# A change to a kernel

A Trainium2 kernel in Tile. Each change is traced through the code before it is run; then its result is given, and at the end why.

## The inputs

From the reference program:

~~~python
D_MODEL = 2048
BATCH = 1
SEQ = 256
DEPTH = 2
HEAD_DIM = 128
FOX_HEADS = 8
FOX_WIDTH = FOX_HEADS * HEAD_DIM
DSA_HEADS = 8
DSA_KV_HEADS = 2
DSA_WIDTH = DSA_HEADS * HEAD_DIM
DSA_KV_WIDTH = DSA_KV_HEADS * HEAD_DIM
IDX_HEADS = 16
IDX_DIM = 64
TOPK_MAX = 256
SSD_HEADS = 32
SSD_HEAD_DIM = 64
SSD_WIDTH = SSD_HEADS * SSD_HEAD_DIM
SSD_GROUPS = 4
SSD_STATE = 128
SSD_CHUNK = 128
CONV_WIDTH = 4
CONV_CH = SSD_WIDTH + 2 * SSD_GROUPS * SSD_STATE
N_BRANCH = 3
Q_BLOCK = 128
ROPE_THETA = 500000.0
ROPE_FRACTION = 4
EPS = 1e-6
SPLIT_SIZES = (
    FOX_WIDTH, FOX_WIDTH, FOX_WIDTH, FOX_HEADS, FOX_WIDTH,
    DSA_WIDTH, DSA_KV_WIDTH, DSA_KV_WIDTH,
    IDX_HEADS * IDX_DIM, IDX_DIM, IDX_HEADS, DSA_WIDTH,
    SSD_WIDTH, CONV_CH, SSD_HEADS,
    N_BRANCH * D_MODEL,
)
N_IN = sum(SPLIT_SIZES)
F32 = jnp.float32
DEPTH_2 = 1
LRU_WIDTH = D_MODEL
LRU_BLOCKS = 16
LRU_BLOCK_DIM = LRU_WIDTH // LRU_BLOCKS
LRU_C = 8.0
CONV_LEFT = 2
N_HEADS = 16
N_KV_HEADS = 4
def setup_inputs(seed=0):
    out = dict(first_inputs(seed))
    for name, value in second_inputs(seed + 1).items():
        if name != "x":
            out[name + "_2"] = value
    return out
def setup_inputs(seed=0):
    import zlib
    import numpy as np
    out = dict(_drawn_inputs(seed))
    spreads = {}
    factors = {'norm_w': 5.233,
     'b_ada': 2.821,
     'fox_q_norm': 8.0,
     'fox_k_norm': 8.0,
     'dsa_q_norm': 8.0,
     'dsa_k_norm': 8.0,
     'conv_b': 8.0,
     'd_skip': 23.384,
     'ssd_norm': 6.535,
     'b_merge': 8.0,
     'norm_pre_w_2': 2.691,
     'lru_b_r_2': 64.0,
     'lru_b_i_2': 64.0,
     'attn_sink_2': 64.0,
     'norm_post_w_2': 26.745,
     'conv_b_2': 6.787}
    for name, (base, spread) in spreads.items():
        noise = np.random.default_rng([zlib.crc32(name.encode()), seed]).standard_normal(out[name].shape)
        drawn = base * np.exp(spread * noise) if base else spread * noise
        out[name] = __import__('jax').numpy.asarray(drawn.astype(out[name].dtype))
    for name, factor in factors.items():
        out[name] = (out[name] * factor).astype(out[name].dtype)
    return out
~~~

## The kernel

This version passes the check below. Parts that the changes do not touch are left out, as marked.

~~~python
import math
from contextlib import ExitStack
import numpy as np
import concourse.bass as bass
import concourse.tile as tile
from concourse import mybir
F32 = mybir.dt.float32
F32R = mybir.dt.float32r
I32 = mybir.dt.int32
AF = mybir.ActivationFunctionType
OP = mybir.AluOpType
AX = mybir.AxisListType
PSUM = bass.MemoryType.PSUM
DRAM = bass.MemoryType.DRAM
T = 256
D = 2048
KT = D // 128
EPS = 1e-6
NEG = -1e30
USED = -3e38
HD = 128
QK = HD ** -0.5
IDX_SCALE = (64 ** -0.5) * (16 ** -0.5)
THETA = 500000.0
CHUNKS = (4,) * 4
R_EVERY = 6
NARROW = {(2,'gl')}
NARROW_TAGS = (("out", 15), ("out2", 15))
M_LEAD = 6
DENSITY = {(): 0.2, ("fq",): 0.7, ("fk",): 0.7, ("fv",): 0.7, ("fg",): 0.7, ("mg", 2): 0.4, ("o", 2): 0.4,
           ("mg", 1): 0.5, ("o", 1): 0.5, ("mg", 0): 0.6, ("o", 0): 0.6}
FQ, FK, FV, FF, FG = 0, 1024, 2048, 3072, 3080
DQ, DK, DV, IQ, IK, IW, DG = 4104, 5128, 5384, 5640, 6664, 6728, 6744
SZ, SXBC, SDT, MG = 7768, 9816, 12888, 12920
UL2, GL2, Q2, K2, V2, GA2, ML2, MA2 = 0, 2048, 4096, 6144, 6656, 7168, 9216, 11264
def cols(*spans):
    return list(spans)
def f_item(tag, l, src, spans, kt=KT, row0=0):
    return dict(kind="F", tag=tag, l=l, src=src, spans=spans, kt=kt, row0=row0, ng=kt // 8)
def t_item(tag, l, src, spans):
    return dict(kind="T", tag=tag, l=l, src=src, spans=spans, kt=KT, row0=0, ng=KT // 2)
def g_item(items):
    return dict(kind="G", tag=("head",), l=items[0]["l"], items=items, ng=KT // 2)
def h_item(items, k):
    return dict(kind="H", tag=("held",), l=items[0]["l"], items=items, k=k, ng=1)
def c_item(items, k0, kc):
    return dict(kind="C", tag=("chunk",), l=items[0]["l"], items=items, k0=k0, kc=kc, ng=1)
def a_item(l, n):
    return dict(kind="A", tag=("ada", n), l=l, src="w_ada", n=n, ng=2)
def span(c0, n):
    return f_span(c0, n)
def f_span(c0, n):
    return [(c0, c0 + n)]
def spread(items, extra, lo, hi):
    out = list(items[:lo])
    body = items[lo:hi]
    e = 0
    for i, it in enumerate(body):
        out.append(it)
        want = (i + 1) * len(extra) // len(body)
        out.extend(extra[e:want])
        e = want
    out.extend(items[hi:])
    return out
def spread_by(items, extra, weight):
    out, e, done = [], 0, 0.0
    total = sum(weight(f) for f in items)
    for f in items:
        out.append(f)
        done += weight(f)
        want = int(done * len(extra) / total + 1e-6)
        out.extend(extra[e:want])
        e = want
    return out + extra[e:]
def plan():
    out = []
    for l in range(2):
        w = "w_in"
        it = []
        misc = f_item(("misc",), l, w, [(IK, IK + 64), (SDT, SDT + 32), (IW, IW + 16), (FF, FF + 8), (None, 8)])
        pairs = []
        for g in range(4):
            pairs.append((f_item(("bs", g), l, w, span(SXBC + 2048 + 128 * g, 128)),
                          f_item(("cs", g), l, w, span(SXBC + 2560 + 128 * g, 128))))
        for n in range(16):
            pairs.append((f_item(("xs", n), l, w, span(SXBC + 128 * n, 128)),
                          f_item(("sz", n), l, w, span(SZ + 128 * n, 128))))
        if l == 0:
            flat = [f for pr in pairs for f in pr]
            held, rest = [misc] + flat[0:7:2] + flat[1:6:2], flat[7:39]
            k0, before = 0, []
            for kc in CHUNKS:
                ada = [a_item(0, 16 * h + k) for k in range(k0, k0 + kc) for h in range(2)]
                out += spread(before, ada, 0, len(before) - 3) if before else ada
                n = 8 // kc
                before = [h_item(held, k) for k in range(k0, k0 + kc)]
                before += [c_item(rest[i:i + n], k0, kc) for i in range(0, 32, n)]
                k0 += kc
            out += before
            it.append(flat[39])
        else:
            it.append(g_item([misc, pairs[0][0], pairs[0][1], pairs[1][0]]))
            it.append(pairs[1][1])
            it += [f for pr in pairs[2:] for f in pr]
        for g in range(2):
            it.append(t_item(("iq", g), l, w, span(IQ + 512 * g, 512)))
        for g in range(2):
            it.append(t_item(("dq", g), l, w, span(DQ + 512 * g, 512)))
        it.append(t_item(("dkv",), l, w, [(DK, DK + 256), (DV, DV + 256)]))
        for n in range(8):
            it.append(f_item(("dg", n), l, w, span(DG + 128 * n, 128)))
        mg = [f_item(("mg", 2, n), l, w, span(MG + 4096 + 128 * n, 128)) for n in range(16)]
        lead = M_LEAD if l == 0 else 1
        it += mg[:lead]
        for n in range(16):
            it.append(f_item(("o", 2, n), l, "w_o_ssd", span(128 * n, 128)))
            it += mg[lead + n:lead + n + 1]
        for g in range(2):
            it.append(t_item(("fq", g), l, w, span(FQ + 512 * g, 512)))
        for g in range(2):
            it.append(t_item(("fk", g), l, w, span(FK + 512 * g, 512)))
        for g in range(2):
            it.append(t_item(("fv", g), l, w, span(FV + 512 * g, 512)))
        for n in range(8):
            it.append(f_item(("fg", n), l, w, span(FG + 128 * n, 128)))
        for b, src in ((1, "w_o_dsa"), (0, "w_o_fox")):
            for n in range(16):
                it.append(f_item(("mg", b, n), l, w, span(MG + 2048 * b + 128 * n, 128)))
                it.append(f_item(("o", b, n), l, src, span(128 * n, 128), kt=8))
        if l == 0:
            extra = [a_item(0, 32 + n) for n in range(16)] + [a_item(1, n) for n in range(48)]
            it = spread_by(it, extra, lambda f: f["ng"] * DENSITY.get(f["tag"][:2], DENSITY.get(f["tag"][:1], DENSITY[()])))
        for n in range(16):
            it.append(f_item(("out", n), l, "w_out", span(128 * n, 128)))
        out += it
    l, w = 2, "w_in_2"
    it = []
    u = [f_item(("ul", n), l, w, span(UL2 + 128 * n, 128)) for n in range(16)]
    it.append(g_item(u[:4]))
    q = [t_item(("q2", g), l, w, span(Q2 + 512 * g, 512)) for g in range(4)]
    q += [t_item(("k2",), l, w, span(K2, 512)), t_item(("v2",), l, w, span(V2, 512))]
    lru = [dict(kind="R", tag=("lru", n), l=l, n=n, ng=1) for n in range(16)]
    g2 = [f_item(("gl", n), l, w, span(GL2 + 128 * n, 128)) for n in range(16)]
    far = 0
    for f in u[4:] + g2 + q + [f_item(("ga", n), l, w, span(GA2 + 128 * n, 128)) for n in range(16)]:
        it.append(f)
        far += f["ng"]
        if far >= R_EVERY and lru:
            it.append(lru.pop(0))
            far = 0
    for b, src, c0 in ((0, "w_proj_a_2", ML2), (1, "w_proj_b_2", MA2)):
        for n in range(16):
            it.append(f_item(("m2", b, n), l, w, span(c0 + 128 * n, 128)))
            it.append(f_item(("o2", b, n), l, src, span(128 * n, 128)))
    for n in range(16):
        it.append(f_item(("out2", n), l, "w_out_2", span(128 * n, 128)))
    out += it
    return out
def _take(w, spans):
    parts = []
    for a, b in spans:
        parts.append(np.zeros((w.shape[0], b), w.dtype) if a is None else w[:, a:b])
    return parts[0] if len(parts) == 1 else np.concatenate(parts, axis=1)
def pack_weights(inputs, items):
    ng = sum(it["ng"] for it in items)
    out = np.empty((ng, 128, 1024), np.float32)
    j = 0
    def mat(it):
        w = inputs[it.get("src", "w_in")]
        return w[it["l"]] if it["l"] < 2 else w[0]
    for it in items:
        n, kind = it["ng"], it["kind"]
        dst = out[j:j + n]
        if kind == "F":
            w = _take(mat(it), it["spans"])
            dst.reshape(n, 128, 8, 128)[:] = w.reshape(n, 8, 128, 128).transpose(0, 2, 1, 3)
        elif kind == "T":
            w = _take(mat(it), it["spans"])
            dst.reshape(n, 128, 2, 512)[:] = w.reshape(n, 2, 128, 512).transpose(0, 2, 1, 3)
        elif kind == "G":
            for i, f in enumerate(it["items"]):
                w = _take(mat(f), f["spans"])
                dst.reshape(n, 128, 2, 4, 128)[:, :, :, i] = w.reshape(n, 2, 128, 128).transpose(0, 2, 1, 3)
        elif kind == "C":
            kc, m = it["kc"], len(it["items"])
            for i, f in enumerate(it["items"]):
                w = _take(mat(f), f["spans"])[128 * it["k0"]:128 * (it["k0"] + kc)]
                dst.reshape(128, m, kc, 128)[:, i] = w.reshape(kc, 128, 128).transpose(1, 0, 2)
        elif kind == "H":
            for i, f in enumerate(it["items"]):
                dst.reshape(128, 8, 128)[:, i] = _take(mat(f), f["spans"])[128 * it["k"]:128 * it["k"] + 128]
        elif kind == "A":
            w = mat(it)[:, 128 * it["n"]:128 * it["n"] + 128]
            dst[:] = w.reshape(2, 1024, 128).transpose(0, 2, 1)
        elif kind == "R":
            r, i = inputs["lru_w_r_2"][0], inputs["lru_w_i_2"][0]
            dst[:] = 0
            for q, w in enumerate((r[0], i[0], r[1], i[1])):
                dst.reshape(128, 8, 128)[:, q] = w[it["n"]]
        j += n
    return out
def _c(v):
    return np.ascontiguousarray(np.asarray(v)).reshape(-1, 128).T
LCOLS = dict(nw=16, bada=48, cw=96, cb=24, dsk=16, ssdn=16, bm=48, fqn=1, fkn=1, dqn=1, dkn=1)
LROWS = dict(dtb=32, bff=8, alog=32, dqr=32, dkr=32)
BCOLS = dict(nw=16, cw=64, cb=16, br=32, bi=32, lam=32, post=16)
CONST = dict(ident=128, tri=128, cmask=384, band=512, r2c=64, r2s=64, invf=24)
def offsets(d):
    o, out = 0, {}
    for k, n in d.items():
        out[k] = (o, o + n)
        o += n
    return out, o
def layer_cols(inputs, l):
    one = np.ones(32, np.float32)
    g = {k: inputs[k][l] for k in ("norm_w", "b_ada", "conv_w", "conv_b", "d_skip", "ssd_norm", "b_merge",
                                   "fox_q_norm", "fox_k_norm", "dsa_q_norm", "dsa_k_norm")}
    v = dict(nw=_c(g["norm_w"]), bada=_c(g["b_ada"]), cw=np.concatenate([_c(g["conv_w"][j]) for j in range(4)], 1),
             cb=_c(g["conv_b"]), dsk=_c(np.repeat(g["d_skip"], 64)), ssdn=_c(g["ssd_norm"]), bm=_c(g["b_merge"]),
             fqn=_c(g["fox_q_norm"]), fkn=_c(g["fox_k_norm"]),
             dqn=_c(np.concatenate([one, g["dsa_q_norm"][32:]])), dkn=_c(np.concatenate([one, g["dsa_k_norm"][32:]])))
    return np.concatenate([v[k] for k in LCOLS], 1)
def layer_rows(inputs, l):
    v = dict(dtb=inputs["dt_bias"][l], bff=inputs["b_fox_f"][l], alog=inputs["a_log"][l],
             dqr=inputs["dsa_q_norm"][l][:32], dkr=inputs["dsa_k_norm"][l][:32])
    return np.concatenate([v[k] for k in LROWS])
def block_cols(inputs):
    v = dict(nw=_c(inputs["norm_pre_w_2"][0]), cw=np.concatenate([_c(inputs["conv_w_2"][0][j]) for j in range(4)], 1),
             cb=_c(inputs["conv_b_2"][0]), br=_c(inputs["lru_b_r_2"][0]), bi=_c(inputs["lru_b_i_2"][0]),
             lam=_c(inputs["lru_lambda_2"][0]), post=_c(inputs["norm_post_w_2"][0]))
    return np.concatenate([v[k] for k in BCOLS], 1)
def constants():
    i = np.arange(128)
    f32 = np.float32
    tri = (i[:, None] <= i[None, :]).astype(f32)
    cm = np.zeros((128, 384), f32)
    cm[:, 0:128] = np.where(i[None, :] <= i[:, None], 0.0, NEG)
    cm[:, 256:384] = cm[:, 0:128]
    q = i[:, None, None] + 128 * np.arange(2)[None, :, None]
    band = np.where(np.abs(np.arange(T)[None, None, :] - q) <= 128, 0.0, NEG).astype(f32).reshape(128, 512)
    inv = (f32(THETA) ** (-np.arange(0, 32, 2, dtype=f32) / f32(32))).astype(f32)
    ang = (np.arange(T, dtype=f32)[:, None] * inv[None, :]).astype(f32)
    c, s = np.cos(ang).astype(f32), np.sin(ang).astype(f32)
    r2c = np.concatenate([c, c], 1).reshape(2, 128, 32).transpose(1, 0, 2).reshape(128, 64)
    r2s = np.concatenate([-s, s], 1).reshape(2, 128, 32).transpose(1, 0, 2).reshape(128, 64)
    i16 = (f32(THETA) ** (-np.arange(16, dtype=f32) / f32(16))).astype(f32)
    i8 = (f32(THETA) ** (-np.arange(8, dtype=f32) / f32(8))).astype(f32)
    invf = np.broadcast_to(np.concatenate([i16, i8]), (128, 24))
    v = dict(ident=np.eye(128, dtype=f32), tri=tri, cmask=cm, band=band,
             r2c=r2c, r2s=r2s, invf=invf)
    return np.ascontiguousarray(np.concatenate([v[k] for k in CONST], 1).astype(f32))
def host_arrays(inputs):
    inputs = {k: np.asarray(v) for k, v in inputs.items()}
    xT = np.ascontiguousarray(inputs["x"][0].T.reshape(KT, 128, T))
    return dict(
        ws=pack_weights(inputs, plan()),
        xT=xT,
        c=np.ascontiguousarray(inputs["c"].reshape(D)),
        pos=np.ascontiguousarray(inputs["positions"].reshape(T)),
        lcols=np.stack([layer_cols(inputs, l) for l in range(2)]),
        lrows=np.stack([layer_rows(inputs, l) for l in range(2)]),
        bcols=block_cols(inputs),
        sink=np.ascontiguousarray(inputs["attn_sink_2"].reshape(16)),
        consts=constants(),
    )
WAIT = "wait"
LEAD = 3
SLOT = 2.56
SLACK = 4.0
AHEAD = 5.0
BEHIND = 3.0
YIELDS = 1.0
MISC_WAIT = 2
RAW = 6
SPLIT = 4
class Side:
    def __init__(self, name, gen):
        self.name, self.gen, self.over, self.need = name, gen, False, ()
    def step(self):
        try:
            r = next(self.gen)
        except StopIteration:
            self.over = True
            return None
        self.need = () if r == WAIT else r or ()
        return r
def pipeline(stages, n, ready=None):
    ticks, t, last = [], 0, -1
    for ph, f, *bank in stages:
        if ph <= last:
            t += 1
        last = ph
        ticks.append((t, ph, f, bank))
    for now in range(n + t):
        while ready is not None and now < n and not ready(now):
            yield WAIT
        for group in ((0,), (1, 2)):
            work = [(f, now - tk, bank) for ph in group for tk, p, f, bank in reversed(ticks) if p == ph and 0 <= now - tk < n]
            yield tuple(b[i % len(b)] for _, i, bank in work for b in bank)
            for f, i, _ in work:
                f(i)
class Meter:
    def __init__(self, engine, issue, column):
        self.engine, self.issue, self.column, self.t = engine, issue, column, 0.0
    def __getattr__(self, name):
        f = getattr(self.engine, name)
        def call(*args, **kw):
            out = kw["out"] if "out" in kw else args[0]
            n = 1
            for d in out.shape[1:]:
                n *= d
            self.t += self.issue + n * self.column
            return f(*args, **kw)
        return call
class Kernel:
    def __init__(self, ctx, tc, ins, out, dbg=None):
        self.tc, self.nc, self.ins, self.out, self.dbg = tc, tc.nc, ins, out, dbg or {}
        nc = self.nc
        self.G, self.E = nc.gpsimd, nc.tensor
        self.V, self.S = Meter(nc.vector, 0.068, 1 / 960), Meter(nc.scalar, 0.1, 1 / 1200)
        self.clock = 0.0
        pool = lambda name, bufs, **kw: ctx.enter_context(tc.tile_pool(name=name, bufs=bufs, **kw))
        self.pc = pool("const", 1)
        self.pw = pool("weights", 1)
        self.pu = pool("u", 1)
        self.pk = pool("work", 1)
        self.ps = pool("psum", 1, space=PSUM)
        self.pd = pool("dram", 1, space=DRAM)
        self.sides, self.named, self.open, self.stepping = [], {}, {}, None
        self.pending, self.sums = [], {}
        self.chunk_at = {sum(CHUNKS[:i]): kc for i, kc in enumerate(CHUNKS)}
        self.count = self.drained = 0
    def k1(self, name, shape=(128, 256), dtype=F32):
        self.count += 1
        return self.pk.tile(list(shape), dtype, name=f"{name}_{self.count}", tag="k1", bufs=K1)
    def k2(self, name, shape=(128, 512), dtype=F32):
        self.count += 1
        return self.pk.tile(list(shape), dtype, name=f"{name}_{self.count}", tag="k2", bufs=K2B)
    def small(self, name, shape, dtype=F32, bufs=8):
        self.count += 1
        return self.pk.tile(list(shape), dtype, name=f"{name}_{self.count}", tag="small", bufs=bufs)
    def mm(self, n=512):
        self.count += 1
        return self.ps.tile([128, n], F32, name=f"mm_{self.count}", tag="mm", bufs=4)
    def bank(self, which, shape=(128, 512)):
        assert self.open.get(which) in (None, self.stepping), (which, self.open)
        if self.stepping:
            self.open[which] = self.stepping
        self.count += 1
        return self.ps.tile(list(shape), F32, name=f"{which}_{self.count}", tag=which, bufs=1)
    def close(self, which):
        del self.open[which]
    def const(self, name, shape, dtype=F32):
        return self.pc.tile(list(shape), dtype, name=name)
    def tap(self, name, ap):
        if name in self.dbg:
            self.nc.gpsimd.dma_start(self.dbg[name], ap)
    def side(self, name, gen):
        s = Side(name, gen)
        self.sides.append(s)
        self.named[name] = s
        return s
    def step(self, s):
        if any(self.open.get(b) not in (None, s) for b in s.need):
            return False
        self.stepping = s
        r = s.step()
        self.stepping = None
        if s.over:
            self.sides.remove(s)
        return r != WAIT
    def require(self, name):
        s = self.named[name]
        while not s.over:
            self.drained += 1
            if not self.step(s) and not any(self.step(o) for o in list(self.sides) if o is not s):
                raise RuntimeError(f"{name} waits for a later item")
    def run_sides(self):
        self.clock = max(self.clock, self.V.t - AHEAD, self.S.t - AHEAD)
        for e in (self.V, self.S):
            e.t = max(e.t, self.clock - SLACK)
        for i, s in enumerate(list(self.sides)):
            if max(self.V.t, self.S.t) < self.clock + BEHIND - i * YIELDS or s.name == "consts":
                self.step(s)
    def load(self, j):
        if j >= len(self.slots):
            return
        t = self.pw.tile([128, 1024], F32, name=f"raw_{j}", tag="raw", bufs=RAW)
        w = 512 if self.slots[j][0]["kind"] == "R" else 1024
        self.nc.sync.dma_start(t[:, 0:w], self.ins["ws"][j, :, 0:w])
        self.raw[j] = t
    def prep(self, j):
        if j >= len(self.slots):
            return
        it, gi = self.slots[j]
        raw = self.raw.pop(j)
        if it["kind"] == "A":
            self.ada_row(it, gi, raw)
        else:
            hi = self.pw.tile([128, 1024], F32R, name=f"hi_{j}", tag="hi", bufs=SPLIT)
            lo = self.pw.tile([128, 1024], F32R, name=f"lo_{j}", tag="lo", bufs=SPLIT)
            w = 512 if it["kind"] == "R" else 1024
            self.S.copy(hi[:, 0:w], raw[:, 0:w])
            self.V.tensor_sub(lo[:, 0:w], raw[:, 0:w], hi[:, 0:w])
            self.hl[j] = (hi, lo)
        self.load(j + RAW)
    def run(self):
        items = plan()
        self.slots = [(it, gi) for it in items for gi in range(it["ng"])]
        self.raw, self.hl = {}, {}
        self.setup()
        first = next(j for j, (it, gi) in enumerate(self.slots) if it["kind"] != "A")
        for j in range(first):
            self.prep(j)
        self.square_x()
        self.rstd = self.k1("rstd")
        self.S.copy(self.rstd, self.rstd_of_stat())
        self.chunk_input(0)
        ahead = first
        for j, (it, gi) in enumerate(self.slots):
            if it["kind"] == "A":
                continue
            self.flush()
            while len(self.hl) <= LEAD and ahead < len(self.slots):
                self.prep(ahead)
                ahead += 1
            if gi == 0:
                self.begin(it)
            self.products(it, gi, *self.hl.pop(j))
            self.clock += SLOT / 2 if it["kind"] == "R" else SLOT
            if gi == it["ng"] - 1:
                self.later(1, lambda it=it: self.done(it))
            self.run_sides()
        while self.pending:
            self.flush()
        self.finish()
        print("steps drained", self.drained)
    def later(self, n, f):
        self.pending.append([n, f])
    def flush(self):
        now, rest = [], []
        for e in self.pending:
            e[0] -= 1
            (now if e[0] <= 0 else rest).append(e)
        self.pending = rest
        for _, f in now:
            f()
    def begin(self, it):
        getattr(self, "need_" + it["kind"], lambda it: None)(it)
        kind = it["kind"]
        if kind == "H":
            if it["k"] == 0:
                self.held = [self.bank(w) for w in ("sA", "sB", "sC", "sD")]
            it["psum"] = self.held
        else:
            n = {"F": 1, "T": 2, "G": 4, "R": 2, "C": 4 // it.get("kc", 4)}[kind]
            it["psum"] = [self.mm(256 if (it["l"], it["tag"][0]) in NARROW or it["tag"] in NARROW_TAGS else 512) for _ in range(n)]
        it["cat"] = self.operand(it["l"], (it["items"][0] if kind in "GCH" else it)["tag"])
    def f_block(self, p, hi, lo, x, first, last):
        self.E.matmul(p, hi, x, start=first, stop=False, skip_group_check=True)
        self.E.matmul(p[:, 256:512], lo, x[:, 0:256], start=False, stop=last, skip_group_check=True)
    def one_block(self, p, hi, lo, x, first, last):
        self.E.matmul(p, hi, x[:, 0:256], start=first, stop=False, skip_group_check=True)
        self.E.matmul(p, hi, x[:, 256:512], start=False, stop=False, skip_group_check=True)
        self.E.matmul(p, lo, x[:, 0:256], start=False, stop=last, skip_group_check=True)
    def products(self, it, gi, hi, lo):
        kind, cat, ps = it["kind"], it.get("cat"), it["psum"]
        if kind == "F":
            for kk in range(8):
                k = gi * 8 + kk
                s = slice(kk * 128, kk * 128 + 128)
                block = self.one_block if ps[0].shape[1] == 256 else self.f_block
                block(ps[0], hi[:, s], lo[:, s], cat(k), k == 0, k == it["kt"] - 1)
        elif kind == "G":
# ... lines 475 to 533 left out
    def take_sums(self, pair, t):
        for h, f in enumerate(pair):
            v, (name, *n) = t[:, 256 * h:256 * h + 256], f["tag"]
            if name == "misc":
                self.misc = v
            else:
                {"bs": self.raw_b, "cs": self.raw_c, "xs": self.raw_xs, "sz": self.raw_sz}[name][n[0]] = v
    def consume(self, l, tag, ps):
        getattr(self, "on_" + tag[0])(l, tag, ps)
# ... lines 543 to 557 left out
    def split2(self, cat, z, scale=None):
        hi, lo = cat[:, 0:256], cat[:, 256:512]
        if scale is None:
            self.S.copy(hi, z)
            self.V.tensor_sub(lo, z, hi)
        else:
            self.S.activation(hi, z, AF.Copy, scale=scale)
            self.V.scalar_tensor_tensor(lo, z, scale, hi, op0=OP.mult, op1=OP.subtract)
    def evac(self, p, name, wide=False):
        t = self.k2(name, (128, 256)) if wide else self.k1(name)
        if p.shape[1] == 256:
            self.S.copy(t, p)
        else:
            self.S.copy(t, p[:, 256:512])
            self.V.tensor_add(t, p[:, 0:256], t)
        return t
    def setup(self):
# ... lines 575 to 583 left out
        for i, t in enumerate(xs):
            nc.sync.dma_start(t.rearrange("p (k t) -> p k t", k=2), self.ins["xT"][2 * i:2 * i + 2].rearrange("k p t -> p k t"))
        for j in range(3, RAW):
            self.load(j)
        self.xsrc = self.ins["xT"]
        co, nco = offsets(CONST)
        C = self.const("consts", [128, nco])
# ... lines 591 to 612 left out
    def square_x(self):
        self.open_stat()
        for k in range(KT):
            sq = self.k1("sq")
            self.S.activation(sq, self.x[k], AF.Square)
            self.add_stat(sq, k == 0, k == KT - 1)
    def constants(self):
# ... lines 620 to 670 left out
        MAGIC = 12582912.0
# ... lines 672 to 700 left out
    def softplus(self, out, z, n):
        V = self.V
# ... lines 703 to 716 left out
    def open_stat(self):
        self.stat = self.bank("sD", (128, 2, 128))
    def add_stat(self, sq, first, last):
        for t in range(2):
            self.E.matmul(self.stat[:, t], sq[:, t * 128:t * 128 + 128], self.ones, start=first and t == 0, stop=last,
                          skip_group_check=True)
# ... lines 723 to 733 left out
    def newton(self, r, v, t):
        V = self.V
        V.tensor_mul(t, r, r)
        V.scalar_tensor_tensor(t, t, -0.5, v, op0=OP.mult, op1=OP.mult)
        V.scalar_tensor_tensor(r, t, 1.5, r, op0=OP.add, op1=OP.mult)
    def warm(self):
        t = self.small("warm", [128, 1])
        self.S.activation(t, self.ones[:, 0:1], AF.Sqrt)
    def rstd_of_stat(self):
        V, E = self.V, self.E
# ... lines 744 to 754 left out
    def make_u(self, l, k0, k1):
        V = self.V
        for k in range(k0, k1 + 1):
            if k < k1:
                self.u_product(l, k)
                self.u_high(l, k)
            if k > k0:
                self.u_low(l, k - 1)
    def u_product(self, l, k):
        if k == 0:
            self.u = self.pu.tile([128, KT, 512], F32R, name=f"u{l}", tag="u")
# ... lines 766 to 771 left out
    def u_high(self, l, k):
        if l < 2:
            self.S.activation(self.u[:, k, 0:256], self.ut[k], AF.Identity, bias=self.mods[l][:, k:k + 1])
        else:
            self.S.copy(self.u[:, k, 0:256], self.ut[k])
    def u_low(self, l, k):
        hi, lo, t = self.u[:, k, 0:256], self.u[:, k, 256:512], self.ut.pop(k)
        if l < 2:
            self.V.scalar_tensor_tensor(lo, t, self.mods[l][:, k:k + 1], hi, op0=OP.add, op1=OP.subtract)
        else:
            self.V.tensor_sub(lo, t, hi)
    def chunk_input(self, k0):
        kc = self.chunk_at[k0]
        self.finish_mods(0, 0, 2, k0, k0 + kc)
        self.make_u(0, k0, k0 + kc)
    def need_H(self, it):
        if it["k"] == 0:
            self.start_layer(0)
    def need_G(self, it):
        l = it["l"]
        self.rstd = self.rstd_of_stat()
        self.make_u(l, 0, KT)
        if l < 2:
            self.start_layer(l)
        else:
            self.start_block2()
# ... lines 798 to 811 left out
    def finish_mods(self, l, h0, h1, a, b):
        V = self.V
# ... lines 814 to 822 left out
    def do_rope(self, x, half, heads, c, s):
        V = self.V
# ... lines 825 to 842 left out
    def on_misc(self, l, tag, ps):
        self.misc = self.evac(ps[0], "misc")
    def on_bs(self, l, tag, ps):
        self.raw_b[tag[1]] = self.evac(ps[0], "bsr", True)
    def on_cs(self, l, tag, ps):
        self.raw_c[tag[1]] = self.evac(ps[0], "csr", True)
    def on_xs(self, l, tag, ps):
        self.raw_xs[tag[1]] = self.evac(ps[0], "xsr", True)
    def on_sz(self, l, tag, ps):
        self.raw_sz[tag[1]] = self.evac(ps[0], "szr", True)
    def misc_chain(self, l):
        V, S, E = self.V, self.S, self.E
# ... lines 855 to 869 left out
        self.iw = self.pk.tile([128, 2, 16], F32, name=f"iw{l}", tag="iw")
# ... lines 871 to 880 left out
        self.dt = self.pk.tile([128, 2, 32], F32, name=f"dt{l}", tag="dt")
# ... lines 882 to 901 left out
        self.acs = self.pk.tile([128, 2, 64], F32, name=f"acs{l}", tag="acs")
# ... lines 903 to 907 left out
        self.rows_d = self.pd.tile([64, 256], F32, name=f"rows_d{l}")
# ... lines 909 to 915 left out
        for h in range(2):
            t = self.pk.tile([128, 256], F32, name=f"ik{h}_{l}", tag=f"ik{h}")
# ... lines 918 to 923 left out
    def row_bcast(self, r0, n, name):
        t = self.k2(name, (128, n, 256))
        src = self.rows_d
        self.nc.gpsimd.dma_start(t, bass.AP(tensor=src.tensor, offset=src.offset + r0 * 256,
                                            ap=[[0, 128], [256, n], [1, 256]]))
        return t
    def conv(self, l, x, ch):
        V = self.V
        w = lambda j: self.lc[l]["cw"][:, 24 * j + ch:24 * j + ch + 1]
        h = self.k1("h")
        V.tensor_scalar(h, x, w(3), self.lc[l]["cb"][:, ch:ch + 1], op0=OP.mult, op1=OP.add)
        for s in (1, 2, 3):
            V.scalar_tensor_tensor(h[:, s:], x[:, :T - s], w(3 - s), h[:, s:], op0=OP.mult, op1=OP.add)
        return h
    def ssd(self, l):
        V, S, E, G = self.V, self.S, self.E, self.G
# ... lines 940 to 942 left out
        def b0(g):
            st[g]["hb"] = self.conv(l, self.raw_b.pop(g), 16 + g)
            st[g]["hc"] = self.conv(l, self.raw_c.pop(g), 20 + g)
        def b1(g):
            for k in "bc":
                t = st[g]["t" + k] = self.k1("t" + k)
                S.activation(t, st[g]["h" + k], AF.Tanh)
        def b2(g):
            for k in "bc":
                o = st[g][k] = self.k1("bs" if k == "b" else "cs")
                V.scalar_tensor_tensor(o, st[g]["t" + k], 1.0, st[g]["h" + k], op0=OP.add, op1=OP.mult)
        def b3(g):
            p = self.bank("sAsB"[g % 2 * 2:][:2], (128, 3, 128))
            E.transpose(p[:, 2], st[g]["b"][:, 0:128], self.ident)
            for c in range(2):
                s = slice(c * 128, c * 128 + 128)
                E.matmul(p[:, c], st[g]["b"][:, s], st[g]["c"][:, s], start=True, stop=True)
            st[g]["p"] = p
        def b4(g):
            p = st[g]["p"]
            cbm[g] = self.k1("cbm", (128, 2, 128))
            V.tensor_mul(cbm[g], p[:, 0:2], self.tri[:, None, :].to_broadcast([128, 2, 128]))
        def b5(g):
            btok[g] = self.k1("btok", (128, 128))
            S.copy(btok[g], st[g]["p"][:, 2])
            self.close("sAsB"[g % 2 * 2:][:2])
            cst[g] = st[g]["c"]
            st[g].clear()
# ... lines 971 to 976 left out
        def a0(n):
            d = w[n]
            if n + 2 < 16:
                abc[n + 2] = self.row_bcast(2 * n + 4, 2, "abc")
            d["h"] = self.conv(l, self.raw_xs.pop(n), n)
# ... lines 982 to 1004 left out
        def a3(n):
            d = w[n]
            p = d["p"] = self.bank("sA", (128, 2, 2, 64))
            for c in range(2):
                E.transpose(p[:, c], d["xs"][:, c * 128:c * 128 + 128], self.ident)
        def a4(n):
            d = w[n]
            xd = d["xd"] = self.k1("xd", (128, 2, 2, 64))
            self.close("sA")
            V.tensor_mul(xd, d["p"], self.dt[:, :, 2 * n:2 * n + 2, None].to_broadcast([128, 2, 2, 64]))
            xe = d["xe"] = self.k1("xe", (128, 2, 64))
            for i in range(2):
                V.tensor_scalar(xe[:, i], xd[:, 0, i], d["end"][:, i:i + 1], None, op0=OP.mult)
        def a5(n):
            d = w[n]
            d["ts"] = self.k1("ts")
            S.activation(d["ts"], self.raw_sz[n], AF.Tanh, scale=0.5)
        def a6(n):
            d = w[n]
            p = d["p"] = self.bank("sB", (128, 128))
            E.matmul(p, btok[n // 4], d["xe"].rearrange("p h d -> p (h d)"), start=True, stop=True)
        def a7(n):
            d = w[n]
            G.tensor_scalar(d["ts"], d["ts"], 1.0, None, op0=OP.add)
            G.tensor_mul(d["ts"], d["ts"], self.raw_sz.pop(n))
        def a8(n):
            d = w[n]
            d["st"] = self.k1("st", (128, 128))
            S.copy(d["st"], d["p"])
            self.close("sB")
        def a9(n):
            d = w[n]
            p = d["p"] = self.bank("sC", (128, 256))
            for i in range(2):
                r = slice(i * 64, i * 64 + 64)
                E.matmul(p[r, 0:128], d["xd"][:, 0, i], d["E"][:, i, 0], start=True, stop=True, skip_group_check=True)
                E.matmul(p[r, 128:256], d["xd"][:, 1, i], d["E"][:, i, 1], start=True, stop=False, skip_group_check=True)
                E.matmul(p[r, 128:256], d["st"][:, r], d["ea"][:, i], start=False, stop=True, skip_group_check=True)
        def a10(n):
            d = w[n]
            if n % 2 == 0:
                ytile[n // 2] = self.k2("y", (128, 2, 256))
            y = d["y"] = ytile[n // 2][:, n % 2]
            self.close("sC")
            V.scalar_tensor_tensor(y, d["xs"], self.lc[l]["dsk"][:, n:n + 1], d["p"], op0=OP.mult, op1=OP.add)
            V.scalar_tensor_tensor(y, y, 0.5, d["ts"], op0=OP.mult, op1=OP.mult)
        def a11(n):
            d = w[n]
            d["sq"] = self.k1("ysq")
            S.activation(d["sq"], d["y"], AF.Square)
        def a12(n):
            d = w[n]
            if n % 4:
                G.tensor_add(d["sq"], d["sq"], w[n - 1]["sq"])
                w[n - 1].clear()
        def a13(n):
            if n % 4 == 3:
                self.gstat = self.bank("sD", (128, 256))
                E.matmul(self.gstat, self.ones, w[n]["sq"], start=True, stop=True)
        def a14(n):
            if n % 4 == 3:
                g = n // 4
                vg[g] = self.k1("vg")
                self.close("sD")
                V.tensor_scalar(vg[g], self.gstat, 1.0 / 512, EPS, op0=OP.mult, op1=OP.add)
                w[n].clear()
# ... lines 1071 to 1095 left out
    def attention(self, nh, qT, kT, v, scale, mask, gate, put, causal, sink=None, tapname=None):
        V, S, E = self.V, self.S, self.E
        W = 384 if causal else 512
        parts = [(0, 128), (128, 384)] if causal else [(0, 256), (256, 512)]
        w = [dict() for _ in range(nh)]
        def s0(h):
            p = w[h]["p"] = self.bank("sA", (128, W))
            for t, (a, b) in enumerate(parts):
                E.matmul(p[:, a:b], qT(h)[:, t * 128:t * 128 + 128], kT(h)[:, 0:b - a], start=True, stop=True,
                         skip_group_check=True)
# ... lines 1106 to 1120 left out
        def s2(h):
            d = w[h]
            sm = d["sm"] = self.small("sm", [128, 4])
            for t, (a, b) in enumerate(parts):
                S.activation(d["lg"][:, a:b], d["lg"][:, a:b], AF.Exp, bias=d["nm"][:, t:t + 1],
                             accum_out=sm[:, t:t + 1])
            if sink is not None:
                S.activation(sm[:, 2:4], d["nm"], AF.Exp, bias=sink(h))
        def s3(h):
            d = w[h]
            sm = d["sm"]
            if sink is not None:
                V.tensor_add(sm[:, 0:2], sm[:, 0:2], sm[:, 2:4])
            V.reciprocal(sm[:, 0:2], sm[:, 0:2])
            for t, (a, b) in enumerate(parts):
                V.tensor_scalar(d["lg"][:, a:b], d["lg"][:, a:b], sm[:, t:t + 1], None, op0=OP.mult)
# ... lines 1137 to 1146 left out
        def s5(h):
            d = w[h]
            d["pT"] = self.k2("pT", (128, W))
            self.close("sB")
            S.copy(d["pT"], d["p"])
        def s6(h):
            d = w[h]
            p = d["p"] = self.bank("sC", (128, 256))
            E.matmul(p, v(h, 0), d["pT"][:, 0:256], start=True, stop=False, skip_group_check=True)
            if causal:
                E.matmul(p[:, 128:256], v(h, 1), d["pT"][:, 256:384], start=False, stop=True, skip_group_check=True)
            else:
                E.matmul(p, v(h, 1), d["pT"][:, 256:512], start=False, stop=True, skip_group_check=True)
        def s7(h):
            d = w[h]
            d["z"] = self.k1("az")
            self.close("sC")
            V.scalar_tensor_tensor(d["z"], d["p"], 0.5, gate(h), op0=OP.mult, op1=OP.mult)
            if h == 0 and tapname:
                self.tap(tapname, d["z"])
        def s8(h):
            d = w[h]
            d["o"] = put(h)
            S.copy(d["o"][:, 0:256], d["z"])
        def s9(h):
            d = w[h]
            V.tensor_sub(d["o"][:, 256:512], d["z"], d["o"][:, 0:256])
            d.clear()
        yield from pipeline([(2, s0, ("sA",)), (0, s1), (1, s2), (0, s3), (2, s4, ("sB",)), (1, s5), (2, s6, ("sC",)), (0, s7),
                             (1, s8), (0, s9)], nh)
    def head_stats(self, xs, nh, name, l):
        ss = self.pk.tile([128, 2, nh], F32, name=f"{name}_{l}_{self.count}", tag="hst", bufs=4)
        self.count += 1
        for t in range(2):
            for h in range(nh):
                j = self.k1("junk", (128, 128))
                self.S.activation(j, xs[t][:, h * 128:h * 128 + 128], AF.Square, accum_out=ss[:, t, h:h + 1])
        return ss
    def head_rstd(self, ss):
        sh = list(ss.shape)
        v, t = self.small("hv", sh), self.small("ht", sh)
        self.V.tensor_scalar(v, ss, 1.0 / HD, EPS, op0=OP.mult, op1=OP.add)
        self.S.activation(t, v, AF.Sqrt)
        self.V.reciprocal(ss, t)
        self.newton(ss, v, t)
# ... lines 1192 to 1208 left out
    def evac_t(self, ps, name):
        out = []
        for t in range(2):
            x = self.k2(name)
            self.S.copy(x, ps[t])
            out.append(x)
        return out
    def on_iq(self, l, tag, ps):
        self.iq_tiles[tag[1]] = self.evac_t(ps, "iq")
        if tag[1] == 0:
            self.iqT = {}
            self.side(f"idx{l}", self.index(l))
    def index(self, l):
        V, S, E = self.V, self.S, self.E
# ... lines 1223 to 1235 left out
            def s0(h):
                p = w[h]["p"] = self.bank("sAsD"[h % 2 * 2:][:2], (128, 384))
                q, k = qT[h // 2], self.ik[h % 2]
                E.matmul(p[:, 0:128], q[:, 0:128], k[:, 0:128], start=True, stop=True, skip_group_check=True)
                E.matmul(p[:, 128:384], q[:, 128:256], k, start=True, stop=True, skip_group_check=True)
            def s1(h):
                r = w[h]["r"] = self.k2("relu", (128, 384))
                S.activation(r, w[h]["p"], AF.Relu)
                self.close("sAsD"[h % 2 * 2:][:2])
            def s2(h):
                r = w[h]["r"]
                hh = 8 * g + h
                for t, (a, b) in enumerate(((0, 128), (128, 384))):
                    V.scalar_tensor_tensor(acc[:, a:b], r[:, a:b], self.iw[:, t, hh:hh + 1], acc[:, a:b],
                                           op0=OP.mult, op1=OP.add)
                w[h].clear()
# ... lines 1252 to 1264 left out
    def on_dq(self, l, tag, ps):
        self.dq_tiles[tag[1]] = self.evac_t(ps, "dq")
    def on_dkv(self, l, tag, ps):
        self.dkv = self.evac_t(ps, "dkv")
        self.side(f"dsa{l}", self.dsa(l))
    def on_dg(self, l, tag, ps):
        self.silu2(ps[0], "dg", self.dgs, tag[1])
    def on_fg(self, l, tag, ps):
        self.silu2(ps[0], "fg", self.fgs, tag[1])
# ... lines 1274 to 1281 left out
        def last():
            self.V.scalar_tensor_tensor(t, t, 1.0, z, op0=OP.add, op1=OP.mult)
            dst[key] = t
# ... lines 1285 to 1288 left out
    def dsa(self, l):
        V, S, E = self.V, self.S, self.E
# ... lines 1291 to 1297 left out
        def weigh(xs, nh, row):
            for t in range(2):
                x = xs[t].rearrange("p (h d) -> p h d", d=128)
                V.tensor_mul(x[:, :, 0:32], x[:, :, 0:32], row[:, None, :].to_broadcast([128, nh, 32]))
                self.do_rope(x, 16, nh, c[:, t], s[:, t])
# ... lines 1303 to 1327 left out
        def out(h):
            self.ydsa[h] = self.k2("ydsa", dtype=F32R)
            return self.ydsa[h]
# ... lines 1331 to 1333 left out
    def on_fq(self, l, tag, ps):
        self.fq_tiles[tag[1]] = self.evac_t(ps, "fq")
        if tag[1] == 0:
            self.side(f"fox{l}", self.fox(l))
    def on_fk(self, l, tag, ps):
        self.fk_tiles[tag[1]] = self.evac_t(ps, "fk")
    def on_fv(self, l, tag, ps):
        self.fv_tiles[tag[1]] = self.evac_t(ps, "fv")
    def fox(self, l):
        V, S, E, G = self.V, self.S, self.E, self.G
# ... lines 1344 to 1378 left out
        def mask(h):
            return masks.pop(h)
        def make_mask(h):
            if h % 2 == 0:
                fb[0] = self.row_bcast(32 + h, 2, "fbc")
            m = masks[h] = self.k2("fm", (128, 384))
            for t, (a, b) in enumerate(((0, 128), (128, 384))):
                G.tensor_scalar(m[:, a:b], fb[0][:, h % 2, 0:b - a], -1.0, self.acs[:, t, 32 + h:33 + h], op0=OP.mult,
                                op1=OP.add)
            G.tensor_add(m, m, self.cmask)
# ... lines 1389 to 1391 left out
        def out(h):
            self.yfox[h] = self.k2("yfox", dtype=F32R)
            return self.yfox[h]
        def q_of(h):
            if h not in masks:
                make_mask(h)
            return qT[h]
# ... lines 1399 to 1410 left out
    def on_mg(self, l, tag, ps):
        b, n = tag[1:]
        self.mgt[b, n] = self.gate_tile(ps[0], self.lc[l]["bm"][:, 16 * b + n:16 * b + n + 1], "mg")
    def merge(self, key, n, p, first, last):
        V = self.V
        z = p if p.shape[1] == 256 else self.evac(p, "o")
        def add():
            o = self.mgt.pop((key, n))
            V.scalar_tensor_tensor(o, o, 1.0, z, op0=OP.add, op1=OP.mult)
            if first:
                self.merged[n] = o
            else:
                V.tensor_add(self.merged[n], self.merged[n], o)
        def split():
            self.mcat[n] = self.k2("mcat", dtype=F32R)
            self.split2(self.mcat[n], self.merged.pop(n), scale=0.5)
        self.later(1, add)
        if last:
            self.later(2, split)
    def on_o(self, l, tag, ps):
        b, n = tag[1:]
        self.merge(b, n, ps[0], b == 2, b == 0)
        if b == 0 and n == 0:
            self.xin = {}
        if b == 0 and n >= 12:
            self.fetch_x(n - 12)
    def fetch_x(self, k):
        if k < KT:
            self.xin[k] = self.k1("xin")
            self.nc.gpsimd.dma_start(self.xin[k], self.xsrc[k])
    def on_out(self, l, tag, ps):
        n = tag[1]
        V, p = self.V, ps[0]
        self.fetch_x(n + 4)
        if n == 0:
            self.x = []
            self.xdst = self.pd.tile([KT, 128, T], F32, name=f"x_d{l}")
        x = self.xin.pop(n)
        g = self.mods[l][:, 32 + n:33 + n]
        for a in range(0, p.shape[1], 256):
            V.scalar_tensor_tensor(x, p[:, a:a + 256], g, x, op0=OP.mult, op1=OP.add)
        self.x.append(x)
        self.nc.gpsimd.dma_start(self.xdst[n], x)
        if n == KT - 1:
            self.xsrc = self.xdst
        if n == 2:
            self.warm()
        if n == 0:
            self.tap(f"x{l + 1}", x)
        if n < KT - 1:
            self.later(1, lambda: self.square_in(x, n))
        else:
            while self.pending:
                self.flush()
            self.square_in(x, n)
    def start_block2(self):
        self.ul, self.ucat, self.ufull = {}, {}, {}
        self.q2t, self.gl, self.ga = {}, {}, {}
        self.ya, self.yb, self.mcat, self.merged, self.mgt = {}, {}, {}, {}, {}
        self.lru_raw = {}
        self.side("conv2", self.conv2())
        self.side("ya", self.lru())
    def on_ul(self, l, tag, ps):
        self.ul[tag[1]] = self.evac(ps[0], "ul", True)
    def conv2(self):
        V, S = self.V, self.S
        for n in range(16):
            while n not in self.ul or len(self.ucat) >= 3:
                yield WAIT
            x = self.ul.pop(n)
            w = lambda j: self.bc["cw"][:, 16 * j + n:16 * j + n + 1]
            u = self.ufull[n] = self.k1("u2")
            V.tensor_scalar(u, x, w(2), self.bc["cb"][:, n:n + 1], op0=OP.mult, op1=OP.add)
            V.scalar_tensor_tensor(u[:, 2:], x[:, :T - 2], w(0), u[:, 2:], op0=OP.mult, op1=OP.add)
            V.scalar_tensor_tensor(u[:, 1:], x[:, :T - 1], w(1), u[:, 1:], op0=OP.mult, op1=OP.add)
            V.scalar_tensor_tensor(u[:, :T - 1], x[:, 1:], w(3), u[:, :T - 1], op0=OP.mult, op1=OP.add)
            yield
            cat = self.k2("ucat", dtype=F32R)
            S.copy(cat[:, 0:256], u)
            yield
            V.tensor_sub(cat[:, 256:512], u, cat[:, 0:256])
            self.ucat[n] = cat
            yield
    def need_R(self, it):
        while it["n"] not in self.ucat:
            assert self.step(self.named["conv2"])
    def on_lru(self, l, tag, ps):
        n = tag[1]
        for d in range(2):
            for q in range(2):
                z = self.lru_raw[n, d, q] = self.k1("rz")
                b = self.bc["br" if q == 0 else "bi"][:, 16 * d + n:16 * d + n + 1]
                self.S.activation(z, ps[d][:, q * 256:q * 256 + 256], AF.Tanh, scale=0.5, bias=b)
    def on_gl(self, l, tag, ps):
        self.silu2(ps[0], "gl", self.gl, tag[1])
    def on_ga(self, l, tag, ps):
        self.silu2(ps[0], "ga", self.ga, tag[1])
    def lru(self):
        V, S, G = self.V, self.S, self.G
        for m in range(8):
            while (2 * m + 1, 1, 1) not in self.lru_raw:
                yield WAIT
            seqs = [(2 * m + s, d) for s in range(2) for d in range(2)]
            A, W, Q, C = {}, {}, {}, {}
            for k in seqs:
                z, w, q = self.lru_raw.pop(k + (0,)), self.k1("lw"), self.k1("lsq")
                c = slice(16 * k[1] + k[0], 16 * k[1] + k[0] + 1)
                S.activation(w, z, AF.Tanh, scale=self.c4n[:, c], bias=self.c4n[:, c])
                S.activation(z, z, AF.Exp, scale=self.c4[:, c], bias=self.c4[:, c])
                S.activation(q, z, AF.Square)
                A[k], W[k], Q[k] = z, w, q
                if k[1]:
                    yield
            for k in seqs:
                V.scalar_tensor_tensor(W[k], Q[k], 1.0, W[k], op0=OP.add, op1=OP.mult)
                g = self.lru_raw[k + (1,)]
                V.scalar_tensor_tensor(g, g, 1.0, self.ufull[k[0]], op0=OP.add, op1=OP.mult)
                if k[1]:
                    yield
            for k in seqs:
                S.activation(W[k], W[k], AF.Sqrt)
            yield
            for n in (2 * m, 2 * m + 1):
                f, b = W[n, 0], W[n, 1]
                for k in ((n, 0), (n, 1)):
                    V.scalar_tensor_tensor(W[k], self.lru_raw.pop(k + (1,)), 0.5, W[k], op0=OP.mult, op1=OP.mult)
                V.tensor_tensor_scan(f, A[n, 0], f, 0.0, OP.mult, OP.add)
                V.tensor_tensor_scan(b[:, ::-1], A[n, 1][:, ::-1], b[:, ::-1], 0.0, OP.mult, OP.add)
                V.tensor_add(f, f, b)
                del self.ufull[n]
                yield
            for n in (2 * m, 2 * m + 1):
                h = W[n, 0]
                while n not in self.gl:
                    yield WAIT
                V.scalar_tensor_tensor(h, h, 0.5, self.gl.pop(n), op0=OP.mult, op1=OP.mult)
                if n == 0:
                    self.tap("ya", h)
            yield
            for n in (2 * m, 2 * m + 1):
                C[n] = self.k2("ya", dtype=F32R)
                S.copy(C[n][:, 0:256], W[n, 0])
            yield
            for n in (2 * m, 2 * m + 1):
                V.tensor_sub(C[n][:, 256:512], W[n, 0], C[n][:, 0:256])
                self.ya[n] = C[n]
            yield
    def on_q2(self, l, tag, ps):
        self.q2t[tag[1]] = self.evac_t(ps, "q2")
        if tag[1] == 0:
            self.side("yb", self.window())
    def on_k2(self, l, tag, ps):
        self.k2t = self.evac_t(ps, "kk2")
    def on_v2(self, l, tag, ps):
        self.v2t = self.evac_t(ps, "vv2")
    def window(self):
        qT, kT = {}, {}
        self.k2t = getattr(self, "k2t", None)
        self.v2t = getattr(self, "v2t", None)
        def turn(xs, put, h0):
            for t in range(2):
                self.do_rope(xs[t].rearrange("p (h d) -> p h d", d=128), 16, 4, self.r2c[:, t], self.r2s[:, t])
                yield
            part = {}
            yield from self.to_heads(xs, 4, None, part)
            for h in range(4):
                put[h0 + h] = part[h]
        for g in range(4):
            while g not in self.q2t:
                yield WAIT
            yield from turn(self.q2t.pop(g), qT, 4 * g)
        while self.v2t is None:
            yield WAIT
        yield from turn(self.k2t, kT, 0)
        while 15 not in self.ga:
            yield WAIT
        def out(h):
            self.yb[h] = self.k2("yb", dtype=F32R)
            return self.yb[h]
        yield from self.attention(
            16, lambda h: qT[h], lambda h: kT[h // 4], lambda h, t: self.v2t[t][:, (h // 4) * 128:(h // 4) * 128 + 128],
            lambda h, t: QK, lambda h: self.band, lambda h: self.ga.pop(h), out, False,
            sink=lambda h: self.sink[:, h:h + 1], tapname="yb")
    def on_m2(self, l, tag, ps):
        self.mgt[tag[1], tag[2]] = self.gate_tile(ps[0], None, "m2")
    def on_o2(self, l, tag, ps):
        b, n = tag[1:]
        self.merge(b, n, ps[0], b == 0, b == 1)
    def on_out2(self, l, tag, ps):
        n = tag[1]
        if n == 0:
            self.fin = []
            self.xin = {}
        if n == 2:
            self.warm()
        o = self.evac(ps[0], "fin", True)
        self.fin.append(o)
        self.fetch_x(n)
        if n < KT - 1:
            self.later(1, lambda: self.square_in(o, n))
        else:
            while self.pending:
                self.flush()
            self.square_in(o, n)
    def finish(self):
        V = self.V
        r = self.rstd_of_stat()
        for n in range(KT + 1):
            if n < KT:
                o = self.fin[n]
                V.scalar_tensor_tensor(o, o, self.bc["post"][:, n:n + 1], r, op0=OP.mult, op1=OP.mult)
            if n:
                o = self.fin[n - 1]
                V.tensor_add(o, o, self.xin.pop(n - 1))
                self.nc.sync.dma_start(self.out[n - 1], o)
K1 = 30
K2B = 35
def build(nc, tc, ins, out, dbg=None):
    with ExitStack() as ctx:
        k = Kernel(ctx, tc, ins, out, dbg)
        ctx.enter_context(tc.manual_schedule())
        k.run()
def kernel(**inputs):
    import concourse.bacc as bacc
    from concourse.bass_utils import run_bass_kernel_spmd
    nc = bacc.Bacc("TRN2", target_bir_lowering=False, num_devices=1)
    arrays = host_arrays(inputs)
    aps = {n: nc.dram_tensor(f"in_{n}_dram", a.shape, mybir.dt.from_np(a.dtype), kind="ExternalInput").ap()
           for n, a in arrays.items()}
    out = nc.dram_tensor("out_0_dram", (KT, 128, T), F32, kind="ExternalOutput").ap()
    with tile.TileContext(nc) as tc:
        build(nc, tc, aps, out)
    r = run_bass_kernel_spmd(nc, [{f"in_{n}_dram": a for n, a in arrays.items()}], core_ids=[0])
    got = np.asarray(r.results[0]["out_0_dram"]).reshape(D, T)
    return np.ascontiguousarray(got.T).reshape(1, T, D)
~~~

## The check

Each version is built for the chip and then run in the instruction-level simulator with its race detector on. The run must end, and the outputs must be finite and agree with the reference within bounds. A version can fail by a data race, a semaphore race, a deadlock, NaN or inf, wrong values, a read of memory that it has not written, or a refusal by the build. The simulator fills memory that was never written with NaN and refuses most reads of bytes that still belong to an earlier tile. Tile gives a tile its slot at its first write; tiles of one tag take their slots in the order in which the code first writes them, while other ready work may be reordered; a deadlock over slots is found when the kernel is built.

## Change 1, to the kernel above

~~~diff
--- before.py
+++ after.py
@@ -24,7 +24,7 @@
 THETA = 500000.0
 CHUNKS = (4,) * 4
 R_EVERY = 6
-NARROW = {(2,'gl')}
+NARROW = {}
 NARROW_TAGS = (("out", 15), ("out2", 15))
 M_LEAD = 6
 DENSITY = {(): 0.2, ("fq",): 0.7, ("fk",): 0.7, ("fv",): 0.7, ("fg",): 0.7, ("mg", 2): 0.4, ("o", 2): 0.4,
@@ -1623,8 +1623,8 @@
                 o = self.fin[n - 1]
                 V.tensor_add(o, o, self.xin.pop(n - 1))
                 self.nc.sync.dma_start(self.out[n - 1], o)
-K1 = 30
-K2B = 35
+K1 = 32
+K2B = 34
 def build(nc, tc, ins, out, dbg=None):
     with ExitStack() as ctx:
         k = Kernel(ctx, tc, ins, out, dbg)
~~~

### Trace

1. Hunk one: `NARROW = {(2,'gl')}` becomes `{}`. `begin` reads it to size the `mm` PSUM tile, so the 16 `gl` items of l = 2 get 512 columns, and `products` picks `f_block` for them. Hunk two: `K1` goes from 30 to 32 and `K2B` from 35 to 34. These are the `bufs` of SBUF tags `k1` and `k2`. No semaphore is named.

2. Is `{}` a legal container here? It is an empty dict, and `(2,'gl') in {}` is False. `NARROW_TAGS` still holds `("out", 15)` and `("out2", 15)`. The expression evaluates.

3. Does the wider product fit PSUM? 512 fp32 is 2048 bytes, one bank, and the narrow tile was padded to a bank anyway. Tag `mm` has 4 slots and the single-bank tags sA to sD take the other 4, 8 in all. No growth.

4. Are the `gl` sums still right? `f_block` first writes columns 0:512 with `start=first`, which by the Trainium skill's page on PSUM clears the written bits of the whole bank. `lo` times `x[:, 0:256]` then adds into columns 256:512, where the bits are set. For kk = 0, a middle k and k = 15, column t holds hi·xhi and 256+t holds hi·xlo + lo·xhi. Their sum equals what `one_block` formed.

5. Does the consumer add both halves? `on_gl` calls `silu2`, whose PSUM read is left out. `on_ga`, `on_dg` and `on_fg` already send 512-column tiles through the same function, and `evac` has both branches. It may take an extra `k1` tile, and `K1` grows by 2.

6. Space: a `k1` slot is 256·4 = 1024 bytes and a `k2` slot 512·4 = 2048. The change is +2048 − 2048 = 0 bytes per partition.

7. Does any place need 35 `k2` tiles? At "m2"/"o2" with b = 0, each `o2` sums over k = 0..15. The 16 `ya` tiles, made by `self.k2("ya", dtype=F32R)`, are its natural operand (`operand` is left out), so all would stay live until `o2` (0, 15).

8. Meanwhile `window` runs `attention` once `15 in self.ga`. Its stages fall on ticks s0:0; s1,s2:1; s3,s4:2; s5,s6:3; s7,s8:4; s9:5. That is 21 ticks of two steps, 42 steps, against 64 slots in the b = 0 phase. Meters may delay steps. Approximate free Vector time, near 1 µs per slot against near 3 µs per head, still puts tick 15 inside that phase.

9. Where do the `q` heads live? `to_heads` is left out. Sixteen `qT`, four `kT` and sixteen `ga` at 1 KiB each would make 36 `k1` tiles against the passing 30, if `ga` sits in `k1`. So pairs of heads in `k2` tiles are the likely layout: 8 for q, 2 for k. `evac_t` gives `v2t` 2 more.

10. Hand count at tick 15, at s5(12), which allocates `pT`. Within the group (1,2), phase 1 comes before phase 2, so s8(11) and s5(12) precede s4(13) and s0(15). Live: `ya` 16; `yb` heads 0..11, 12; `lg` of heads 14 and 13 (with W = 512, a 2 KiB tile each), 2; `pT` of 12, 1; q pair (14,15), 1; k pair (2,3), 1; v, 2. The total is 35.

11. Other ticks: at 14, s5(11) sees 16+11+2+1+1+1+2 = 34. At 16 it is 16+13+2+1+2 = 34. At 18, 16+15+1+2 = 34. At 19, with v released, `yb` and `ya` make 32. Early, at 3: 16+0+2+1+7+2+2 = 30. The peak of 35 equals the old `K2B`.

12. With 34 slots, could `pT`(12) wait and go on? The next frees are the q pair and the k pair by s0(15), `lg`(13) by s4(13), or `ya` by later products. In emitted order s6(12), which reads `pT`(12), precedes s4(13) and s0(15) on TensorE. `manual_schedule` suggests the order is kept. ScalarE, a strict FIFO by the Trainium skill's overview, waits for the slot; TensorE stands at s6(12). That is a cycle.

13. Other `k2` peaks: during b = 1, 16 `yb` and up to 16 `mcat` make 32, below 34. The `fin` phase holds 16 `mcat` and 16 `fin`, 32. The dsa, fox and index bodies are partly left out and cannot be totalled.

14. Wrong values, races and space find no support. The one serious fault is slot exhaustion in `k2`, resting on the inferred head layout and the side pacing. The forecast is a deadlock found at build; if the q pairs or `ya` are released earlier than inferred, the version passes.

Verdict before the run: it deadlocks (chance of passing: 40 in 100).

### Result

The version deadlocked.

~~~text
DeadlockException: Deadlock detected!
Tile pT_2868_30775 (needed by I-30776, InstTensorCopy from kernel.py::313) is waiting for a slot of tag 'k2' of pool 'work' (bufs=34); all of that tag's slots are held by hT_2612_28256, hT_2655_28724, lg_2852_30658, lg_2863_30740, vv2_2631_28516, vv2_2632_28518, ya_2409_26258, ya_2410_26260, ya_2439_26571, ya_2440_26573, ya_2474_26891, ya_2475_26893, ya_2511_27212, ya_2512_27214, ya_2546_27631, ya_2547_27633, ya_2596_28105, ya_2597_28107, ya_2635_28540, ya_2636_28542, ya_2685_29030, ya_2686_29032, yb_2746_29871, yb_2757_29953, yb_2768_30035, yb_2779_30117, yb_2790_30199, yb_2801_30281, yb_2812 [cut]
Tile raw_1184_30797 (needed by I-30798, InstDMACopy from kernel.py::390) is waiting for a slot of tag 'raw' of pool 'weights' (bufs=6); all of that tag's slots are held by raw_1178_30551, raw_1179_30590, raw_1180_30633, raw_1181_30672, raw_1182_30715, raw_1183_30754.
If the tiles on a line above must be live at the same time, raise bufs= for their tag or give some of them another tag.
  line 1641, in kernel: with tile.TileContext(nc) as tc:
~~~

## Trying a fix

Steps 10 to 12 found this: pT_2868 is head 12's `pT`, and `K2B = 34` sets it off. The printed holders include two hT, two lg, two vv2 and sixteen ya; the cut yb list would be twelve. Tick 15 must follow the last `ya` product, preserving both counts.

~~~diff
--- before.py
+++ after.py
@@ -1094,5 +1094,5 @@
                 self.split2(self.yssd[n], ytile[n // 2][:, n % 2])
             yield
-    def attention(self, nh, qT, kT, v, scale, mask, gate, put, causal, sink=None, tapname=None):
+    def attention(self, nh, qT, kT, v, scale, mask, gate, put, causal, sink=None, tapname=None, ready=None):
         V, S, E = self.V, self.S, self.E
         W = 384 if causal else 512
@@ -1174,5 +1174,5 @@
             d.clear()
         yield from pipeline([(2, s0, ("sA",)), (0, s1), (1, s2), (0, s3), (2, s4, ("sB",)), (1, s5), (2, s6, ("sC",)), (0, s7),
-                             (1, s8), (0, s9)], nh)
+                             (1, s8), (0, s9)], nh, ready)
     def head_stats(self, xs, nh, name, l):
         ss = self.pk.tile([128, 2, nh], F32, name=f"{name}_{l}_{self.count}", tag="hst", bufs=4)
@@ -1591,5 +1591,5 @@
             16, lambda h: qT[h], lambda h: kT[h // 4], lambda h, t: self.v2t[t][:, (h // 4) * 128:(h // 4) * 128 + 128],
             lambda h, t: QK, lambda h: self.band, lambda h: self.ga.pop(h), out, False,
-            sink=lambda h: self.sink[:, h:h + 1], tapname="yb")
+            sink=lambda h: self.sink[:, h:h + 1], tapname="yb", ready=lambda h: h < 15 or 15 in self.merged)
     def on_m2(self, l, tag, ps):
         self.mgt[tag[1], tag[2]] = self.gate_tile(ps[0], None, "m2")
~~~

Tick 14 peaks at 34 `k2` tiles. `merged[15]` appears after `o2` (0, 15)'s products, so tick 15 can reuse the `ya` slots. It appears before `o2` (1, 0) begins, where the left-out operand code likely requires `yb`. Space is unchanged. The pause keeps five `ga` tiles beside up to sixteen merged tiles; with temporaries about 26 of 32 `k1` slots are likely used. An earlier requirement of `yb` or an uncounted tile is the main risk. Chance of passing: 84 in 100.

The patched version passed the check.

The run confirms that the wait cures the fault with `K1 = 32`, `K2B = 34` and the wide `gl` items kept; it was not run on a chip. It keeps ticks 15 to 20 from overlapping the b = 0 products. "Tick 15 must follow the last `ya` product" is too strong: by the same count a 35th slot would also break this cycle, if SBUF has room for it. The k1 count of "about 26" is unproven, as it rests partly on left-out lines. Where `yb` is first required also lies in a left-out line; the pass shows only that the wait ends in time.

## Why change 1 failed

The case is decided by where the next release stands in the emitted order. At `s5(12)` every `k2` slot is held, and each release comes either after `s6(12)`, which reads the tile that is waiting, or after later products. With the emitted order kept, none can come first. Before the change, `K2B = 35` equalled the peak and left no slot to spare.

On a chip. The build stops while the instructions are being ordered, so no program exists and nothing reaches a chip.

The trace in hindsight. Steps 10 and 12 decided it, and both counts of step 10 hold. Step 12 names the wrong page for ScalarE's strict FIFO: it stands on the Trainium skill's PSUM and TensorE pages, and the fact itself holds. Step 9's layout of heads in pairs was inferred, with `to_heads` left out; the `hT` holders fit it. Step 8's pacing, at "near 1 µs per slot against near 3 µs per head", was a guess, but the deadlock shows that tick 15 fell before the `ya` tiles were released. Step 12's doubt about the kept order under `manual_schedule` is settled by the deadlock for this build. Step 7 took the operand of `o2` from a left-out body, and the held `ya` tiles agree with it.

To carry over. When a change lowers the `bufs` of a shared tag, count the live tiles at each allocation in every phase that uses the tag, in emitted order, including long-lived tiles such as `ya` and `yb`. Where the count exceeds `bufs`, check whether the next release can come without the waiting write, the readers of its tile and what their engines hold behind them; if it cannot, the build deadlocks.
